# A change to a kernel

A Trainium2 kernel in raw Bass. Each change is traced through the code before it is run; then its result is given, and at the end why.

## The inputs

From the reference program:

~~~python
D_MODEL = 2048
BATCH = 1
SEQ = 256
DEPTH = 2
MIX_WIDTH = D_MODEL
SWA_WIDTH = MIX_WIDTH // 2
DN_WIDTH = MIX_WIDTH - SWA_WIDTH
HEAD_DIM = 64
N_Q_HEADS = SWA_WIDTH // HEAD_DIM
KV_GROUP = 8
N_KV_HEADS = N_Q_HEADS // KV_GROUP
WINDOW = 128
BLOCK = 128
ROPE_THETA = 10000.0
DN_HEAD_DIM = 128
DN_HEADS = DN_WIDTH // DN_HEAD_DIM
CONV_WIDTH = 4
CHUNK = 64
N_EXPERTS = 16
N_GROUPS = 4
EXPERTS_PER_GROUP = N_EXPERTS // N_GROUPS
TOP_K = 2
D_EXPERT = D_MODEL // 4
ALPHA = (2 * DEPTH) ** 0.25
BETA_INIT = (8 * DEPTH) ** -0.25
LN_EPS = 1e-5
RMS_EPS = 1e-6
SWA_KV_DIM = N_KV_HEADS * HEAD_DIM
DN_QKV_DIM = 3 * DN_WIDTH
PROJ_SIZES = (SWA_WIDTH, SWA_KV_DIM, SWA_KV_DIM, DN_QKV_DIM, DN_WIDTH, DN_HEADS, DN_HEADS)
PROJ_DIM = sum(PROJ_SIZES)
kernel_name = "hymba_swa_sink_gdn_grouped_moe_deepnorm"
_drawn_inputs = setup_inputs
def setup_inputs(seed: int = 0) -> dict:
    key = jax.random.key(seed)
    ks = jax.random.split(key, 20)
    f32 = jnp.float32
    def nrm(k, shape, scale):
        return jax.random.normal(k, shape, f32) * scale
    x = nrm(ks[0], (BATCH, SEQ, D_MODEL), 1.0)
    positions = jnp.broadcast_to(jnp.arange(SEQ, dtype=jnp.int32), (BATCH, SEQ))
    w_in = nrm(ks[1], (DEPTH, D_MODEL, PROJ_DIM), D_MODEL ** -0.5)
    attn_sinks = nrm(ks[2], (DEPTH, N_Q_HEADS), 0.5)
    conv_w = nrm(ks[3], (DEPTH, CONV_WIDTH, DN_QKV_DIM), CONV_WIDTH ** -0.5)
    a_log = jnp.log(jax.random.uniform(ks[4], (DEPTH, DN_HEADS), f32, 1.0, 16.0))
    dt = jnp.exp(jax.random.uniform(ks[5], (DEPTH, DN_HEADS), f32, math.log(1e-3), math.log(1e-1)))
    dt_bias = dt + jnp.log(-jnp.expm1(-dt))
    dn_norm_w = 1.0 + nrm(ks[6], (DEPTH, DN_HEAD_DIM), 0.02)
    w_out = nrm(ks[7], (DEPTH, MIX_WIDTH, D_MODEL), MIX_WIDTH ** -0.5 * BETA_INIT)
    ln1_g = 1.0 + nrm(ks[8], (DEPTH, D_MODEL), 0.02)
    ln1_b = nrm(ks[9], (DEPTH, D_MODEL), 0.02)
    router_w = nrm(ks[10], (D_MODEL, N_EXPERTS), D_MODEL ** -0.5)
    router_bias = nrm(ks[11], (N_EXPERTS,), 0.01)
    w_gate = nrm(ks[12], (DEPTH, N_EXPERTS, D_MODEL, D_EXPERT), D_MODEL ** -0.5)
    w_up = nrm(ks[13], (DEPTH, N_EXPERTS, D_MODEL, D_EXPERT), D_MODEL ** -0.5)
    w_down = nrm(ks[14], (DEPTH, N_EXPERTS, D_EXPERT, D_MODEL), D_EXPERT ** -0.5 * BETA_INIT)
    ln2_g = 1.0 + nrm(ks[15], (DEPTH, D_MODEL), 0.02)
    ln2_b = nrm(ks[16], (DEPTH, D_MODEL), 0.02)
    return {"x": x, "positions": positions, "w_in": w_in, "attn_sinks": attn_sinks,
            "conv_w": conv_w, "a_log": a_log, "dt_bias": dt_bias, "dn_norm_w": dn_norm_w,
            "w_out": w_out, "ln1_g": ln1_g, "ln1_b": ln1_b, "router_w": router_w,
            "router_bias": router_bias, "w_gate": w_gate, "w_up": w_up, "w_down": w_down,
            "ln2_g": ln2_g, "ln2_b": ln2_b}
def setup_inputs(seed=0):
    import zlib
    import numpy as np
    out = dict(_drawn_inputs(seed))
    spreads = {}
    factors = {'attn_sinks': 4.108, 'dn_norm_w': 3.969}
    for name, (base, spread) in spreads.items():
        noise = np.random.default_rng([zlib.crc32(name.encode()), seed]).standard_normal(out[name].shape)
        drawn = base * np.exp(spread * noise) if base else spread * noise
        out[name] = jnp.asarray(drawn.astype(out[name].dtype))
    for name, factor in factors.items():
        out[name] = (out[name] * factor).astype(out[name].dtype)
    return out
~~~

## The kernel

This version passes the check below. Parts that the changes do not touch are left out, as marked.

~~~python
from contextlib import ExitStack
import numpy as np
import concourse.bass as bass
from concourse import mybir
F32 = mybir.dt.float32
I32 = mybir.dt.int32
ACT = mybir.ActivationFunctionType
ALU = mybir.AluOpType
AX = mybir.AxisListType
P = 128
WINDOW = 128
HEAD_DIM = 64
ROPE_THETA = 10000.0
LN_EPS = 1e-5
RMS_EPS = 1e-6
N_GROUPS = 4
SLOTS = 64
RING = 6
SIN_LIMIT = 3.1415925
class Signal:
    def __init__(self, sem, per):
        self.sem, self.per = sem, per
    def at(self, turn, n):
        return turn * self.per + n
class Steps:
    def __init__(self, eng, counted, turn):
        self.eng, self.counted, self.turn, self.n = eng, counted, turn, 0
    def do(self, ins):
        self.n += 1
        return ins.then_inc(self.counted.sem, 1)
    def sync(self):
        self.eng.wait_ge(self.counted.sem, self.counted.at(self.turn, self.n))
    def link(self, ins):
        self.do(ins)
        self.sync()
    def close(self):
        if self.counted.per != self.n:
            raise ValueError(f"{self.counted.sem.name} takes {self.n} steps a turn, not {self.counted.per}")
def bc(ap, axis, n):
    ap = ap.unsqueeze(axis)
    shape = list(ap.shape)
    shape[axis] = n
    return ap.to_broadcast(shape)
def trunk(nc, x_in, positions, w_in, attn_sinks, conv_w, a_log, dt_bias, dn_norm_w, w_out, ln1_g, ln1_b,
          router_w, router_bias, w_gate, w_up, w_down, ln2_g, ln2_b, out):
    depth, D, proj_dim = w_in.shape
    T = x_in.shape[1]
    NT = T // P
    KC = D // P
    n_q = attn_sinks.shape[1]
# ... lines 51 to 56 left out
    n_exp = router_w.shape[1]
    F = w_gate.shape[3]
    FC = F // P
    EPG = n_exp // N_GROUPS
    EXTRA = 2 * T // SLOTS
    TURNS = n_exp + EXTRA
    ALPHA = float((2 * depth) ** 0.25)
    HALF = n_dn // 2
    PANEL = 512
    PIECE = 4 * PANEL
# ... lines 67 to 71 left out
    IN_PANELS = [("q", 0), ("q", PANEL), ("kv", off_kv)]
    IN_PANELS += [("dn", off_dn + which * dn_dim + half * PANEL) for half in range(2) for which in range(3)]
    IN_PANELS += [("z", off_z), ("z", off_z + PANEL)]
    N_IN = len(IN_PANELS)
    N_OUT = D // PANEL
    MIX_PIECES = 4 * (N_IN + N_OUT)
    EXP_PIECES = 12
    assert MIX_PIECES % RING == 0 and EXP_PIECES == 2 * RING
    MIX_USES = MIX_PIECES // RING
    LEVELS = P.bit_length() - 1
    N_FLAGS = 3 * n_exp
    ctx = ExitStack()
    with ctx:
        def sb(name, shape, dt=F32):
            return ctx.enter_context(nc.sbuf_tensor(name, shape, dt))
        def signal(name, per):
            return Signal(ctx.enter_context(nc.semaphore(name)), per)
        ring = sb("ring", [P, RING, PIECE])
        x_nat = sb("x_nat", [P, NT, D])
        x_t = sb("x_t", [P, KC * T])
        xT = x_t[:, :].rearrange("p (c t) -> p c t", c=KC)
        mix_acc = sb("mix_acc", [P, KC * T])
        mixT = mix_acc[:, :].rearrange("p (c t) -> p c t", c=KC)
        acc = mix_acc[:, :].rearrange("p (t d) -> p t d", t=NT)
        region_a = sb("region_a", [P, 6144])
        probs = region_a[:, :].rearrange("p (h k) -> p h k", h=n_q)
        def dn_mat(i):
            return region_a[:, i * 1024:(i + 1) * 1024].rearrange("p (t h c) -> p t h c", t=NT, h=HALF)
        decay, l_t, a_t, inv, inv_t, masked = (dn_mat(i) for i in range(6))
        xg_t = region_a[:, 0:1024].rearrange("p (c s) -> p c s", c=KC)
        gate_part = region_a[:, 1024:1536]
        up_part = region_a[:, 1536:2048]
        y_part = region_a[:, 2048:4096]
        act_t = region_a[:, 4096:4352]
        hid_t = region_a[:, 4352:4608].rearrange("p (f s) -> p f s", f=FC)
        scat = region_a[:, 4608:4864].rearrange("p (t c) -> p t c", t=NT)
        pick = region_a[:, 4864:4992].rearrange("p (t s) -> p t s", t=NT)
        pick_gated = region_a[:, 4992:5248].rearrange("p (t s) -> p t s", t=NT)
        region_b = sb("region_b", [P, 6144])
        qkv_t = region_b[:, :].rearrange("p (f w h t) -> p f w h t", f=2, w=3, h=HALF)
        region_cd = sb("region_cd", [P, 2 * NT * q_dim])
        region_c = region_cd[:, 0:NT * q_dim]
        q_rot = region_c[:, :].rearrange("p (t n) -> p t n", t=NT)
        z_act = q_rot
        region_d = region_cd[:, NT * q_dim:]
        q_t = region_d[:, :].rearrange("p (c t) -> p c t", t=T)
        o_nat = region_d[:, :].rearrange("p (t n) -> p t n", t=NT)
        ln_par = region_cd[:, 0:2 * D].rearrange("p (g d) -> p g d", g=2)
        k_rot = sb("k_rot", [P, NT, n_kv, 2, HEAD_DIM])
        v_nat = sb("v_nat", [P, NT, n_kv * HEAD_DIM])
        k_t = sb("k_t", [P, n_kv, T])
        v_rot = sb("v_rot", [P, 2 * PANEL])
        rot_a = v_rot[:, 0:PANEL]
        rot_b = v_rot[:, PANEL:2 * PANEL]
        conv_sq = sb("conv_sq", [P, 4 * PANEL])
        conv_y = conv_sq[:, 0:2 * PANEL].rearrange("p (a c) -> p a c", a=2)
        square = conv_sq[:, 2 * PANEL:].rearrange("p (a c) -> p a c", a=2)
        prob_t = sb("prob_t", [P, 4, 3 * P])
        v_beta = v_rot[:, :].rearrange("p (t h c) -> p t h c", t=NT, h=HALF)
        k_in = conv_y[:, 0, :].rearrange("p (h c) -> p h c", h=HALF)
        k_out = conv_y[:, 1, :].rearrange("p (h c) -> p h c", h=HALF)
        v_new = square[:, :, :].rearrange("p t (h c) -> p t h c", h=HALF)
        def w_t(h):
            return prob_t[:, h // 2, (h % 2) * P:(h % 2 + 1) * P]
        def state(h):
            return prob_t[:, 2 + h // 2, (h % 2) * P:(h % 2 + 1) * P]
        ident = sb("ident", [P, P])
        tri = sb("tri", [P, P])
        tri_strict = sb("tri_strict", [P, P])
# ... lines 141 to 143 left out
        slot_id = sb("slot_id", [P, P])
        fold = sb("fold", [P, SLOTS])
        before = sb("before", [P, EPG, EPG])
# ... lines 147 to 178 left out
        r = sb("r", [P, 10, NT, n_exp])
        cmp_a = sb("cmp_a", [P, NT * N_GROUPS, EPG, EPG])
        cmp_b = sb("cmp_b", [P, NT * N_GROUPS, EPG, EPG])
        gr = sb("gr", [P, 3, NT, N_GROUPS])
        cum = sb("cum", [P, 2, N_FLAGS])
        flags = sb("flags", [P, N_FLAGS])
        route_tmp = sb("route_tmp", [P, 2 * EXTRA * N_FLAGS + EXTRA * n_exp])
        hot = route_tmp[:, 0:EXTRA * N_FLAGS].rearrange("p (j i) -> p j i", j=EXTRA)
        hot_w = route_tmp[:, EXTRA * N_FLAGS:2 * EXTRA * N_FLAGS].rearrange("p (j i) -> p j i", j=EXTRA)
        hot_e = route_tmp[:, 2 * EXTRA * N_FLAGS:].rearrange("p (j e) -> p j e", j=EXTRA)
        ext = sb("ext", [P, 3, EXTRA])
        slot_of = sb("slot_of", [P, NT, TURNS])
        gate_of = sb("gate_of", [P, NT, TURNS])
        turns_f = sb("turns_f", [P, depth + 1])
        turns = sb("turns", [P, depth + 1], I32)
        turn_n = sb("turn_n", [P, 1], I32)
        extra_n = sb("extra_n", [P, depth], I32)
        extra_e = sb("extra_e", [P, EXTRA], I32)
        bank = [ctx.enter_context(nc.psum_tensor(f"bank{i}", [P, PANEL], F32)) for i in range(8)]
        consts = signal("consts", 0)
# ... lines 199 to 275 left out
        member_ready = signal("member_ready", 1)
        rank_done = signal("rank_done", 1)
        route_ready = signal("route_ready", 1)
        route_seen = signal("route_seen", 1)
        moe_open = signal("moe_open", 1)
        act_steps = signal("act_steps", 5)
        dve_steps = signal("dve_steps", 347)
        gather_done = signal("gather_done", 2)
        gather_read = signal("gather_read", 2)
        pick_ready = signal("pick_ready", 1)
        gates_ready = signal("gates_ready", 1)
        gateup_done = signal("gateup_done", 2)
        gate_read = signal("gate_read", 1)
        up_read = signal("up_read", 1)
        scat_put = signal("scat_put", 8)
        scat_added = signal("scat_added", 8)
        scat_t_done = signal("scat_t_done", 1)
        scat_ready = signal("scat_ready", 1)
        fold_done = signal("fold_done", 1)
        silu_ready = signal("silu_ready", 1)
        hid_ready = signal("hid_ready", 1)
        down_done = signal("down_done", 4)
        y_ready = signal("y_ready", 4)
        stored = signal("stored", 0)
        w_in_v = w_in.rearrange("l (k p) n -> l p k n", p=P)
        w_out_v = w_out.rearrange("l (k p) n -> l p k n", p=P)
        w_gate_v = w_gate.rearrange("l e (k p) f -> (l e) p k f", p=P)
        w_up_v = w_up.rearrange("l e (k p) f -> (l e) p k f", p=P)
        w_down_v = w_down.rearrange("l e (f p) d -> (l e) p f d", p=P)
        def piece(n):
            return ring[:, n % RING, :].rearrange("p (k n) -> p k n", k=4)
        exp_slot = [ring[:, n, :] for n in range(RING)]
        exp_slot += [region_b[:, n * PIECE:(n + 1) * PIECE] for n in range(3)]
# ... lines 309 to 311 left out
        def _(pool):
            s = Steps(pool, pool_steps, 0)
            def select(ap, op, fill, base, pattern):
                s.link(pool.affine_select(out=ap, in_=ap, compare_op=op, fill=fill, base=base,
                                          pattern=pattern, channel_multiplier=1))
# ... lines 317 to 361 left out
            s.link(pool.iota(iota_i[:, :], pattern=[[0, 2], [1, SLOTS]], base=0, channel_multiplier=0))
            pool.tensor_copy(slot_id[:, :], iota_i[:, :]).then_inc(consts.sem, 1)
        @block.sync
        def _(sp):
            for t in range(NT):
                sp.dma_start(x_nat[:, t, :], x_in[0, t * P:(t + 1) * P, :]).then_inc(once_loaded.sem, 16)
            with nc.allow_non_contiguous_dma(reason="256 positions, one for each token's partition"):
                sp.dma_start(pos_i[:, :], positions.rearrange("b (t p) -> p (b t)", p=P)).then_inc(once_loaded.sem, 16)
# ... lines 370 to 372 left out
            def load(n, first, src):
                sp.wait_ge(ring_free.sem, first + (n + 1 if n < RING else n + 1 + RING))
                dst = piece(n)
                if src.shape[-1] != PANEL:
                    dst = dst[:, :, 0:src.shape[-1]]
                sp.dma_start(dst, src).then_inc(landed[n % RING].sem, 16)
            def expert(first, le, l=None):
                for j in range(EXP_PIECES):
                    if l is None or j >= RING:
# ... lines 382 to 399 left out
                def row(a):
                    return a[bass.ds(l, 1)].rearrange("a n -> (a n)").partition_broadcast(P)
# ... lines 402 to 440 left out
            for t in range(NT):
                sp.dma_start(out[0, t * P:(t + 1) * P, :], x_nat[:, t, :]).then_inc(stored.sem, 16)
            sp.wait_ge(stored.sem, 16 * NT)
        @block.tensor
        def _(pe):
            pe.wait_ge(consts.sem, 1)
            def transposes(g, src, dst):
                for j in range(4):
                    last = pe.transpose(dst[:, j * P:(j + 1) * P], src(j), ident[:, :])
                return last
            def turn_x(l, rnd):
                for g in range(8):
                    t, c = g // 4, 4 * (g % 4)
                    transposes(g, lambda j: x_nat[:, t, (c + j) * P:(c + j + 1) * P], bank[g])\
                        .then_inc(xt_done.sem, 1)
            with pe.Fori(0, depth) as l:
# ... lines 457 to 459 left out
                def arrived(n, before_):
                    pe.wait_ge(landed[n % RING].sem, (before_ + (n // RING + 1)) * 16)
# ... lines 462 to 539 left out
                def square_sums(half):
                    for u in range(4):
                        n = 4 * half + u
                        pe.wait_ge(square_ready.sem, square_ready.at(l, n + 1))
                        if u >= 2:
                            pe.wait_ge(norm_sqrt.sem, norm_sqrt.at(l, n - 1))
                        pe.matmul(bank[4 + u % 2][:, :], ones[:, :], square[:, n % 2, :], start=True, stop=True)\
                            .then_inc(ss_done.sem, 1)
                pe.wait_ge(score_read.sem, score_read.at(l, n_q))
                square_sums(0)
                panel(6)
# ... lines 551 to 575 left out
                pe.wait_ge(g_ready.sem, g_ready.at(l, 1))
                pe.wait_ge(pv_read.sem, pv_read.at(l, n_q // 2))
                for t in range(NT):
                    pe.matmul(bank[4][:, t * n_dn:(t + 1) * n_dn], tri[:, :], g_nat[:, t, :], start=True, stop=True)
# ... lines 580 to 678 left out
                pe.matmul(bank[5][:, 0:n_exp], tri_strict[:, :], member[:, 0, :], start=True, stop=True)
                pe.matmul(bank[5][:, n_exp:2 * n_exp], tri_strict[:, :], member[:, 1, :], start=True, stop=False)
                pe.matmul(bank[5][:, n_exp:2 * n_exp], ones[:, :], member[:, 0, :], start=False, stop=True)
                pe.matmul(bank[5][:, 2 * n_exp:3 * n_exp], ones[:, :], member[:, 0, :], start=True, stop=False)
                pe.matmul(bank[5][:, 2 * n_exp:3 * n_exp], ones[:, :], member[:, 1, :], start=False, stop=True)\
                    .then_inc(rank_done.sem, 1)
                pe.wait_ge(moe_open.sem, l + 1)
                turns1 = pe.value_load(turns[0:1, bass.ds(l + 1, 1)], min_val=1, max_val=depth * TURNS)
                def gather():
                    for c in range(KC):
                        o = bank[c // 8][:, (c % 8) * SLOTS:(c % 8 + 1) * SLOTS]
                        for t in range(NT):
                            m = pe.matmul(o, x_nat[:, t, c * P:(c + 1) * P], pick[:, t, :],
                                          start=(t == 0), stop=(t == NT - 1))
                        if c % 8 == 7:
                            m.then_inc(gather_done.sem, 1)
                SCAT_BANKS = [0, 1, 4, 5, 6, 7, 3, 4]
                def scatter(i, last=False):
                    for n in range(8):
                        t, c = n // 4, n % 4
                        if n == 6 and not last:
                            pe.wait_ge(up_read.sem, i + 1)
                        if n == 7:
                            pe.wait_ge(scat_added.sem, scat_added.at(i + l, 3))
                        pe.matmul(bank[SCAT_BANKS[n]][:, :], scat[:, t, :], y_part[:, c * PANEL:(c + 1) * PANEL],
                                  start=True, stop=True).then_inc(scat_put.sem, 1)
                pe.wait_ge(pick_ready.sem, turns0 + (l + 1))
                gather()
                with pe.Fori(turns0, turns1) as i:
                    uses_e = pe.snap((l + 1) * MIX_USES + i)
                    def here(j):
                        pe.wait_ge(landed[j].sem, ((uses_e if j < RING else i) + 1) * 16)
                    pe.wait_ge(gather_read.sem, (i + l) * 2 + 2)
                    for w in range(2):
                        if w == 1:
                            pe.wait_ge(scat_ready.sem, i + (l + 1))
                        for j in range(4):
                            n = 4 * w + j
                            here(n)
                            for kk in range(4):
                                k = 4 * j + kk
                                side = k % 2
                                m = pe.matmul(bank[2 + w][side * SLOTS:(side + 1) * SLOTS, :], xg_t[:, k, :],
                                              exp_slot[n][:, kk * PANEL:(kk + 1) * PANEL], start=(k < 2), stop=(k >= KC - 2))
                                if k == 0:
                                    m.then_inc(ring_free.sem, 2 - w)
                            m.then_inc(*((ring_free.sem, 1) if j < 3 else (gateup_done.sem, 1)))
                    pe.wait_ge(y_ready.sem, (i + (l + 1)) * 4)
                    scatter(i)
                    pe.wait_ge(gate_read.sem, i + 1)
                    for w, part in enumerate((gate_part, up_part)):
                        for f in range(FC):
                            m = pe.matmul(bank[2][:, (w * FC + f) * SLOTS:(w * FC + f + 1) * SLOTS],
                                          part[:, f * P:(f + 1) * P], fold[:, :], start=True, stop=True)
                            if w == f == 0:
                                m.then_inc(ring_free.sem, 1)
                    m.then_inc(fold_done.sem, 1)
                    pe.wait_ge(pick_ready.sem, i + (l + 2))
                    pe.wait_ge(scat_added.sem, scat_added.at(i + l, 2))
                    gather()
                    pe.wait_ge(gates_ready.sem, i + 1)
                    pe.wait_ge(scat_added.sem, scat_added.at(i + l, 7))
                    pe.transpose(bank[3][:, 0:P], pick_gated[:, 0, :], ident[:, :])
                    pe.transpose(bank[3][:, P:2 * P], pick_gated[:, 1, :], ident[:, :]).then_inc(scat_t_done.sem, 1)
                    pe.wait_ge(scat_added.sem, scat_added.at(i + l, 8))
                    pe.wait_ge(hid_ready.sem, i + 1)
                    for pair in range(2):
                        for c in range(4):
                            for side in range(2):
                                f = 2 * pair + side
                                if c == 0:
                                    here(8 + f)
                                m = pe.matmul(bank[4 + c][side * SLOTS:(side + 1) * SLOTS, :], hid_t[:, f, :],
                                              exp_slot[8 + f][:, c * PANEL:(c + 1) * PANEL],
                                              start=(pair == 0), stop=(pair == 1))
                                if pair == 1 and c == side == 0:
                                    m.then_inc(ring_free.sem, 2)
                            if pair == 1:
                                m.then_inc(down_done.sem, 1)
                pe.wait_ge(scat_ready.sem, turns1 + (l + 1))
                pe.wait_ge(y_ready.sem, (turns1 + (l + 1)) * 4)
                pe.wait_ge(gather_read.sem, (turns1 + l) * 2 + 2)
                scatter(turns1, last=True)
        @block.scalar
        def _(act):
# ... lines 764 to 767 left out
            with act.Fori(0, depth) as l:
                act.wait_ge(layer_open.sem, l + 1)
                s = Steps(act, act_steps, l)
                def read_x(rnd):
                    for g in range(0, 8, 2):
                        t, c = g // 4, 4 * (g % 4)
                        act.wait_ge(xt_done.sem, xt_done.at(l, 8 * rnd + g + 1))
                        act.activation(xT[:, c:c + 4, t * P:(t + 1) * P],
                                       bank[g][:, :].rearrange("p (c t) -> p c t", c=4), ACT.Copy)\
                            .then_inc(xt_act.sem, 1)
                read_x(0)
                act.wait_ge(ab_dve.sem, ab_dve.at(l, 1))
                act.activation(gates[:, 1], gates[:, 0], ACT.Exp, scale=-1.0).then_inc(ab_act.sem, 1)
                s.do(act.activation(gates[:, 7, 0], a_log_b[:, :], ACT.Exp))
                act.activation(gates[:, 8], gates[:, 9], ACT.Exp, scale=-1.0).then_inc(ab_act.sem, 1)
                act.wait_ge(ab_dve.sem, ab_dve.at(l, 2))
                act.activation(gates[:, 3], gates[:, 2], ACT.Ln).then_inc(ab_act.sem, 1)
# ... lines 785 to 793 left out
                def silu(n):
                    p, b = n // 2, n % 2
                    half, w = p // 3, p % 3
                    act.wait_ge(conv_ready.sem, conv_ready.at(l, n + 1))
                    act.activation(qkv_t[:, half, w, 2 * b:2 * b + 2, :].rearrange("p h t -> p (h t)"),
                                   conv_y[:, n % 2, :], ACT.Silu).then_inc(silu_done.sem, 1)
# ... lines 800 to 884 left out
                def layer_norm(rnd, src):
                    for t in range(NT):
                        n = 2 * rnd + t
                        act.wait_ge(res_ready.sem, res_ready.at(l, rnd + 1))
                        act.activation(ln_s[:, 0, t:t + 1], mean_var[:, t, 1:2], ACT.Sqrt, bias=eps_dn[:, 2:3])\
                            .then_inc(ln_sqrt.sem, 1)
                    for t in range(NT):
                        n = 2 * rnd + t
                        act.wait_ge(ln_fac.sem, ln_fac.at(l, n + 1))
                        act.activation(src[:, t, :], src[:, t, :], ACT.Identity, bias=ln_s[:, 2, t:t + 1],
                                       scale=ln_s[:, 1, t:t + 1]).then_inc(ln_norm.sem, 1)
                layer_norm(0, x_nat)
                act.wait_ge(ln_done.sem, ln_done.at(l, 2))
# ... lines 898 to 901 left out
                act.wait_ge(moe_open.sem, l + 1)
                turns0 = act.value_load(turns[0:1, bass.ds(l, 1)], min_val=0, max_val=depth * TURNS)
                turns1 = act.value_load(turns[0:1, bass.ds(l + 1, 1)], min_val=1, max_val=depth * TURNS)
                def gather_out(n):
                    for b in range(2):
                        act.wait_ge(gather_done.sem, n * 2 + (b + 1))
                        act.activation(xg_t[:, 8 * b:8 * b + 8, :].rearrange("p c s -> p (c s)"), bank[b][:, :],
                                       ACT.Copy).then_inc(gather_read.sem, 1)
                gather_out(turns0 + l)
                with act.Fori(turns0, turns1) as i:
                    act.wait_ge(gateup_done.sem, i * 2 + 1)
                    act.activation(gate_part, bank[2][:, :], ACT.Copy).then_inc(gate_read.sem, 1)
                    act.wait_ge(fold_done.sem, i + 1)
                    act.activation(act_t, bank[2][:, 0:FC * SLOTS], ACT.Silu).then_inc(silu_ready.sem, 1)
                    gather_out(i + (l + 1))
                    act.wait_ge(scat_t_done.sem, i + 1)
                    act.activation(scat[:, :, :].rearrange("p t c -> p (t c)"), bank[3][:, 0:NT * P], ACT.Copy)\
                        .then_inc(scat_ready.sem, 1)
                    for c in range(4):
                        act.wait_ge(down_done.sem, i * 4 + (c + 1))
                        act.activation(y_part[:, c * PANEL:(c + 1) * PANEL], bank[4 + c][:, :], ACT.Copy)\
                            .then_inc(y_ready.sem, 1)
                layer_norm(1, acc)
                s.close()
        @block.vector
        def _(dve):
            tt, ts, stt = dve.tensor_tensor, dve.tensor_scalar, dve.scalar_tensor_tensor
            s = Steps(dve, dve_setup, 0)
            dve.wait_ge(consts.sem, 1)
            dve.wait_ge(once_loaded.sem, 16 * 5)
            s.link(dve.tensor_copy(pos_f[:, :], pos_i[:, :]))
            for t in range(NT):
                s.link(ts(ang[:, 0, t, :], inv_freq[:, :], pos_f[:, t:t + 1], None, ALU.mult))
            big = 1.5 * 2.0 ** 23
            parts = (6.28125, 1.93500518798828125e-3, 3.0199159819e-07)
# ... lines 937 to 950 left out
            with dve.Fori(0, depth) as l:
                dve.wait_ge(layer_open.sem, l + 1)
                s = Steps(dve, dve_steps, l)
                def read_x(rnd):
                    for g in range(1, 8, 2):
                        t, c = g // 4, 4 * (g % 4)
                        dve.wait_ge(xt_done.sem, xt_done.at(l, 8 * rnd + g + 1))
                        dve.tensor_copy(xT[:, c:c + 4, t * P:(t + 1) * P],
                                        bank[g][:, :].rearrange("p (c t) -> p c t", c=4)).then_inc(xt_dve.sem, 1)
# ... lines 960 to 1005 left out
                s.do(ts(gates[:, 5], gates[:, 4], 0.0, None, ALU.max))
                ts(gates[:, 2], gates[:, 1], 1.0, None, ALU.add).then_inc(ab_dve.sem, 1)
                dve.wait_ge(ab_act.sem, ab_act.at(l, 3))
                s.do(ts(gates[:, 8], gates[:, 8], 1.0, None, ALU.add))
# ... lines 1010 to 1022 left out
                s.link(tt(gates[:, 3], gates[:, 3], bc(gates[:, 7, 0, :], 1, NT), ALU.mult))
                ts(g_nat[:, :, :], gates[:, 3], -1.0, None, ALU.mult).then_inc(g_ready.sem, 1)
                def conv(p):
                    half, w = p // 3, p % 3
# ... lines 1027 to 1051 left out
                def normalise(half):
                    for u in range(4):
                        n = 4 * half + u
                        w, b = u // 2, u % 2
                        dve.wait_ge(norm_sqrt.sem, norm_sqrt.at(l, n + 1))
                        ra = (rot_a, rot_b)[n % 2]
                        s.link(dve.reciprocal(ra[:, :], ra[:, :]))
                        v = qkv_t[:, half, w, 2 * b:2 * b + 2, :].rearrange("p h t -> p (h t)")
                        tt(v, v, ra[:, :], ALU.mult).then_inc(normed.sem, 1)
                conv(0)
                for h in range(n_q):
                    dve.wait_ge(score_done.sem, score_done.at(l, h + 1))
                    stt(out=probs[:, h, :], in0=bank[4 + h % 4][:, 0:3 * P], scalar=HEAD_DIM ** -0.5,
                        in1=win_mask[:, :], op0=ALU.mult, op1=ALU.add).then_inc(score_read.sem, 1)
                dve.wait_ge(score_read.sem, score_read.at(l, n_q))
                s.do(dve.tensor_reduce(mx[:, 0, :], probs[:, :, 0:P], AX.X, ALU.max))
                s.do(dve.tensor_reduce(mx[:, 1, :], probs[:, :, P:3 * P], AX.X, ALU.max))
                s.sync()
                s.link(tt(mx[:, :, :], mx[:, :, :], bc(sinks[:, :], 1, NT), ALU.max))
                s.do(tt(sink_e[:, :, :], bc(sinks[:, :], 1, NT), mx[:, :, :], ALU.subtract))
                ts(mx[:, :, :], mx[:, :, :], -1.0, None, ALU.mult).then_inc(max_ready.sem, 1)
                conv(1)
                conv(2)
# ... lines 1075 to 1088 left out
                s.do(dve.tensor_copy(gfac[:, 1, :], gc[:, 1, :]))
                tt(gfac[:, 0, :], gc[:, 2, :], gc[:, 0, :], ALU.subtract).then_inc(gc_dve.sem, 1)
                conv(5)
                dve.wait_ge(gc_act.sem, gc_act.at(l, 1))
# ... lines 1093 to 1095 left out
                def heads(ap, half):
                    return ap[:, half * HALF:(half + 1) * HALF]
                def spread(half, t):
                    s.do(tt(decay[:, t], bc(tri[:, :], 1, HALF), bc(heads(g_nat[:, t, :], half), 2, P), ALU.mult))
                    tt(l_t[:, t], bc(ident[:, :], 1, HALF), bc(heads(beta[:, t, :], half), 2, P), ALU.mult)\
                        .then_inc(spread_ready.sem, 1)
                for half in range(2):
                    if half == 0:
                        dve.wait_ge(pt_done.sem, pt_done.at(l, n_q))
                    else:
                        dve.wait_ge(o1_done.sem, o1_done.at(l, 1))
                    spread(half, 0)
                    spread(half, 1)
                    for t in range(NT):
# ... lines 1110 to 1112 left out
                        s.link(tt(decay[:, t], v4, bc(heads(gc[:, t, :], half), 2, P), ALU.subtract))
                        ts(decay[:, t], decay[:, t], 0.0, None, ALU.min).then_inc(decay_arg.sem, 1)
                        dve.wait_ge(pair_done.sem, pair_done.at(l, n + 1))
                        dve.wait_ge(decay_exp.sem, decay_exp.at(l, n + 1))
# ... lines 1117 to 1131 left out
                    s.do(dve.tensor_copy(inv_t[:, 0], bc(ident[:, :], 1, HALF)))
                    dve.tensor_copy(inv_t[:, 1], bc(ident[:, :], 1, HALF)).then_inc(inv_open.sem, 1)
                    for lev in range(LEVELS):
                        for t in range(NT):
# ... lines 1136 to 1174 left out
                def layer_norm(rnd, src, loaded):
                    for t in range(NT):
                        for c in range(D // PANEL):
                            s.do(dve.bn_stats(stats[:, t, c, :], src[:, t, c * PANEL:(c + 1) * PANEL]))
                    s.sync()
                    s.do(dve.memset(ln_s[:, :, :], 0.0))
                    s.do(dve.bn_aggr(mean_var[:, 0, :], stats[:, 0, :, :]))
                    dve.bn_aggr(mean_var[:, 1, :], stats[:, 1, :, :]).then_inc(res_ready.sem, 1)
                    for t in range(NT):
                        n = 2 * rnd + t
                        dve.wait_ge(ln_sqrt.sem, ln_sqrt.at(l, n + 1))
                        s.link(dve.reciprocal(ln_s[:, 1, t:t + 1], ln_s[:, 0, t:t + 1]))
                        stt(out=ln_s[:, 2, t:t + 1], in0=mean_var[:, t, 0:1], scalar=-1.0,
                            in1=ln_s[:, 1, t:t + 1], op0=ALU.mult, op1=ALU.mult).then_inc(ln_fac.sem, 1)
                    dve.wait_ge(loaded.sem, loaded.at(l, 32))
                    for t in range(NT):
                        n = 2 * rnd + t
                        dve.wait_ge(ln_norm.sem, ln_norm.at(l, n + 1))
                        s.link(tt(x_nat[:, t, :], src[:, t, :], ln_par[:, 0, :], ALU.mult))
                        tt(x_nat[:, t, :], x_nat[:, t, :], ln_par[:, 1, :], ALU.add).then_inc(ln_done.sem, 1)
                layer_norm(0, x_nat, ln1_loaded)
                dve.wait_ge(ln_done.sem, ln_done.at(l, 2))
# ... lines 1197 to 1206 left out
                def ranks(values, n, m, out_ap):
                    mine, other = bc(values, 3, m), bc(values, 2, m)
                    ca, cb = cmp_a[:, 0:n], cmp_b[:, 0:n]
                    s.do(tt(ca, other, mine, ALU.is_gt))
                    s.link(tt(cb, other, mine, ALU.is_equal))
                    s.link(tt(cb, cb, bc(before[:, :, :], 1, n), ALU.mult))
                    s.link(tt(ca, ca, cb, ALU.add))
                    s.link(dve.tensor_reduce(out_ap, ca, AX.X, ALU.add))
                def grouped(ap):
                    return ap.rearrange("p t (g e) -> p (t g) e", e=EPG)
# ... lines 1217 to 1257 left out
                for t in range(NT):
                    h1 = hot_w[:, :, 0:n_exp]
                    s.link(tt(h1, hot_e[:, :, :], bc(slot1[:, t, :], 1, EXTRA), ALU.mult))
                    s.link(dve.tensor_reduce(slot_of[:, t, n_exp:], h1, AX.X, ALU.add))
                    s.link(tt(h1, hot_e[:, :, :], bc(gate[:, t, :], 1, EXTRA), ALU.mult))
                    s.link(dve.tensor_reduce(gate_of[:, t, n_exp:], h1, AX.X, ALU.add))
                    s.link(tt(slot_of[:, t, n_exp:], slot_of[:, t, n_exp:], ext[:, 1, :], ALU.subtract))
                    s.link(ts(slot_of[:, t, n_exp:], slot_of[:, t, n_exp:], -1.0, None, ALU.add))
                s.link(ts(turn_n[:, :], ext[:, 2, 0:1], float(n_exp), None, ALU.add))
                s.link(ts(ext[:, 2, 0:1], ext[:, 2, 0:1], turns_f[:, 0:1], float(n_exp), ALU.add, ALU.add))
                s.do(dve.tensor_copy(turns_f[:, 0:1], ext[:, 2, 0:1]))
                dve.memset(scat[:, :, :], 0.0).then_inc(scat_ready.sem, 1)
                dve.memset(y_part, 0.0).then_inc(y_ready.sem, 4)
                s.link(dve.tensor_copy(turns[:, bass.ds(l + 1, 1)], ext[:, 2, 0:1]))
                dve.sem_inc(route_ready.sem, 1)
                dve.sem_inc(moe_open.sem, 1)
                turns0 = dve.value_load(turns[0:1, bass.ds(l, 1)], min_val=0, max_val=depth * TURNS)
                turns1 = dve.value_load(turns[0:1, bass.ds(l + 1, 1)], min_val=1, max_val=depth * TURNS)
                n_turns = dve.value_load(turn_n[0:1, 0:1], min_val=n_exp, max_val=TURNS - 1)
                def pick_tokens(col):
                    for t in range(NT):
                        m = ts(pick[:, t, :], slot_id[:, 0:SLOTS], slot_of[:, t, bass.ds(col, 1)], None, ALU.is_equal)
                    return m
                def pick_gates(col):
                    for t in range(NT):
                        m = ts(pick_gated[:, t, :], slot_id[:, :], slot_of[:, t, bass.ds(col, 1)],
                               gate_of[:, t, bass.ds(col, 1)], ALU.is_equal, ALU.mult)
                    return m
                def add_scattered(i):
                    for n in range(8):
                        t, c = n // 4, n % 4
                        dve.wait_ge(scat_put.sem, scat_put.at(i + l, n + 1))
                        a = acc[:, t, c * PANEL:(c + 1) * PANEL]
                        tt(a, bank[[0, 1, 4, 5, 6, 7, 3, 4][n]][:, :], a, ALU.add).then_inc(scat_added.sem, 1)
                pick_tokens(0).then_inc(pick_ready.sem, 1)
                with dve.Fori(0, n_turns) as turn:
                    i = dve.snap(turns0 + turn)
                    dve.wait_ge(gateup_done.sem, i * 2 + 2)
                    dve.tensor_copy(up_part, bank[3][:, :]).then_inc(up_read.sem, 1)
                    pick_tokens(turn + 1).then_inc(pick_ready.sem, 1)
                    pick_gates(turn).then_inc(gates_ready.sem, 1)
                    add_scattered(i)
                    dve.wait_ge(fold_done.sem, i + 1)
                    dve.wait_ge(silu_ready.sem, i + 1)
                    tt(hid_t[:, :, :].rearrange("p f s -> p (f s)"), bank[2][:, FC * SLOTS:2 * FC * SLOTS], act_t,
                       ALU.mult).then_inc(hid_ready.sem, 1)
                add_scattered(turns1)
                dve.wait_ge(scat_added.sem, scat_added.at(turns1 + l, 8))
                layer_norm(1, acc, ln2_loaded)
                dve.wait_ge(ln_done.sem, ln_done.at(l, 4))
                dve.sem_inc(layer_open.sem, 1)
                s.close()
_INS = ["x", "positions", "w_in", "attn_sinks", "conv_w", "a_log", "dt_bias", "dn_norm_w", "w_out", "ln1_g",
        "ln1_b", "router_w", "router_bias", "w_gate", "w_up", "w_down", "ln2_g", "ln2_b"]
def kernel(**inputs):
# ... lines 1313 to 1318 left out
    for name in _INS:
        a = _np.ascontiguousarray(inputs[name])
        arrays[f"in_{name}_dram"] = a
        args.append(nc.dram_tensor(f"in_{name}_dram", a.shape, _mybir.dt.from_np(a.dtype), kind="ExternalInput").ap())
    shape = tuple(inputs["x"].shape)
    args.append(nc.dram_tensor("out_0_dram", shape, _mybir.dt.float32, kind="ExternalOutput").ap())
# ... lines 1325 to 1328 left out
~~~

## The check

Each version is built for the chip and then run in the instruction-level simulator with its race detector on. The run must end, and the outputs must be finite and agree with the reference within bounds. A version can fail by a data race, a semaphore race, a deadlock, NaN or inf, wrong values, a read of memory that it has not written, or a refusal by the build. The simulator fills memory that was never written with NaN and refuses most reads of bytes that still belong to an earlier tile. The race detector takes semaphore waits and drains, with what follows from them, as order. Queue order serves between TensorE's matmuls and transposes, except in the row-tile case below; on another engine it does not order a compute instruction's write after an earlier compute instruction's read, whatever the distance. It also counts as data races, when nothing orders them, two engines on one PSUM bank and 32-partition quadrant, reads included; two matmuls from different row tiles of one tiling mode into one bank and quadrant; and two Pool instructions in which different Q7 cores both read or both write the same 16 partitions, the cores being counted from each operand's start partition. A wait on an engine's compute instruction covers its earlier compute instructions. Most reads of SBUF or PSUM bytes last written under another tensor's name are refused, padding included.

## Change 1, to the kernel above

~~~diff
--- before.py
+++ after.py
@@ -3,6 +3,7 @@
 import concourse.bass as bass
 from concourse import mybir
 F32 = mybir.dt.float32
+F32R = mybir.dt.float32r
 I32 = mybir.dt.int32
 ACT = mybir.ActivationFunctionType
 ALU = mybir.AluOpType
@@ -93,20 +94,23 @@
         mix_acc = sb("mix_acc", [P, KC * T])
         mixT = mix_acc[:, :].rearrange("p (c t) -> p c t", c=KC)
         acc = mix_acc[:, :].rearrange("p (t d) -> p t d", t=NT)
-        region_a = sb("region_a", [P, 6144])
-        probs = region_a[:, :].rearrange("p (h k) -> p h k", h=n_q)
+        region_a = sb("region_a", [P, 7168])
+        region_a_at = nc.sbuf_base - 4 * 7168
+        probs = region_a[:, 0:6144].rearrange("p (h k) -> p h k", h=n_q)
         def dn_mat(i):
             return region_a[:, i * 1024:(i + 1) * 1024].rearrange("p (t h c) -> p t h c", t=NT, h=HALF)
         decay, l_t, a_t, inv, inv_t, masked = (dn_mat(i) for i in range(6))
-        xg_t = region_a[:, 0:1024].rearrange("p (c s) -> p c s", c=KC)
-        gate_part = region_a[:, 1024:1536]
-        up_part = region_a[:, 1536:2048]
-        y_part = region_a[:, 2048:4096]
-        act_t = region_a[:, 4096:4352]
-        hid_t = region_a[:, 4352:4608].rearrange("p (f s) -> p f s", f=FC)
-        scat = region_a[:, 4608:4864].rearrange("p (t c) -> p t c", t=NT)
-        pick = region_a[:, 4864:4992].rearrange("p (t s) -> p t s", t=NT)
-        pick_gated = region_a[:, 4992:5248].rearrange("p (t s) -> p t s", t=NT)
+        gate_part = region_a[:, 0:512]
+        up_part = region_a[:, 512:1024]
+        act_t = region_a[:, 1024:1280]
+        hid_t = region_a[:, 1280:1536].rearrange("p (f s) -> p f s", f=FC)
+        pick = region_a[:, 1536:1792].rearrange("p (t s) -> p t s", t=NT)
+        y_hi = nc.alloc_sbuf_tensor_at("y_hi", [P, D], F32R, offset=region_a_at + 4 * 1792)
+        y_lo = nc.alloc_sbuf_tensor_at("y_lo", [P, D], F32R, offset=region_a_at + 4 * (1792 + D))
+        scat_rows = nc.alloc_sbuf_tensor_at("scat_rows", [P, NT * P], F32R,
+                                            offset=region_a_at + 4 * (1792 + 2 * D))
+        scat = scat_rows[:, :].rearrange("p (t c) -> p t c", t=NT)
+        assert 1792 + 2 * D + NT * P <= 7168
         region_b = sb("region_b", [P, 6144])
         qkv_t = region_b[:, :].rearrange("p (f w h t) -> p f w h t", f=2, w=3, h=HALF)
         region_cd = sb("region_cd", [P, 2 * NT * q_dim])
@@ -117,6 +121,8 @@
         q_t = region_d[:, :].rearrange("p (c t) -> p c t", t=T)
         o_nat = region_d[:, :].rearrange("p (t n) -> p t n", t=NT)
         ln_par = region_cd[:, 0:2 * D].rearrange("p (g d) -> p g d", g=2)
+        slot_gate = sb("slot_gate", [P, 1])
+        gate_col = sb("gate_col", [P, NT])
         k_rot = sb("k_rot", [P, NT, n_kv, 2, HEAD_DIM])
         v_nat = sb("v_nat", [P, NT, n_kv * HEAD_DIM])
         k_t = sb("k_t", [P, n_kv, T])
@@ -127,6 +133,7 @@
         conv_y = conv_sq[:, 0:2 * PANEL].rearrange("p (a c) -> p a c", a=2)
         square = conv_sq[:, 2 * PANEL:].rearrange("p (a c) -> p a c", a=2)
         prob_t = sb("prob_t", [P, 4, 3 * P])
+        xg_t = prob_t[:, :, :].rearrange("p a c -> p (a c)")[:, 0:KC * SLOTS].rearrange("p (c s) -> p c s", c=KC)
         v_beta = v_rot[:, :].rearrange("p (t h c) -> p t h c", t=NT, h=HALF)
         k_in = conv_y[:, 0, :].rearrange("p (h c) -> p h c", h=HALF)
         k_out = conv_y[:, 1, :].rearrange("p (h c) -> p h c", h=HALF)
@@ -182,7 +189,7 @@
         gr = sb("gr", [P, 3, NT, N_GROUPS])
         cum = sb("cum", [P, 2, N_FLAGS])
         flags = sb("flags", [P, N_FLAGS])
-        route_tmp = sb("route_tmp", [P, 2 * EXTRA * N_FLAGS + EXTRA * n_exp])
+        route_tmp = prob_t[:, :, :].rearrange("p a c -> p (a c)")[:, 0:2 * EXTRA * N_FLAGS + EXTRA * n_exp]
         hot = route_tmp[:, 0:EXTRA * N_FLAGS].rearrange("p (j i) -> p j i", j=EXTRA)
         hot_w = route_tmp[:, EXTRA * N_FLAGS:2 * EXTRA * N_FLAGS].rearrange("p (j i) -> p j i", j=EXTRA)
         hot_e = route_tmp[:, 2 * EXTRA * N_FLAGS:].rearrange("p (j e) -> p j e", j=EXTRA)
@@ -283,18 +290,17 @@
         gather_done = signal("gather_done", 2)
         gather_read = signal("gather_read", 2)
         pick_ready = signal("pick_ready", 1)
-        gates_ready = signal("gates_ready", 1)
         gateup_done = signal("gateup_done", 2)
         gate_read = signal("gate_read", 1)
         up_read = signal("up_read", 1)
         scat_put = signal("scat_put", 8)
         scat_added = signal("scat_added", 8)
-        scat_t_done = signal("scat_t_done", 1)
         scat_ready = signal("scat_ready", 1)
         fold_done = signal("fold_done", 1)
         silu_ready = signal("silu_ready", 1)
         hid_ready = signal("hid_ready", 1)
         down_done = signal("down_done", 4)
+        hi_ready = signal("hi_ready", 4)
         y_ready = signal("y_ready", 4)
         stored = signal("stored", 0)
         w_in_v = w_in.rearrange("l (k p) n -> l p k n", p=P)
@@ -684,24 +690,28 @@
                     .then_inc(rank_done.sem, 1)
                 pe.wait_ge(moe_open.sem, l + 1)
                 turns1 = pe.value_load(turns[0:1, bass.ds(l + 1, 1)], min_val=1, max_val=depth * TURNS)
-                def gather():
+                def gather(added=None):
                     for c in range(KC):
+                        if c == 8 and added is not None:
+                            pe.wait_ge(scat_added.sem, added)
                         o = bank[c // 8][:, (c % 8) * SLOTS:(c % 8 + 1) * SLOTS]
                         for t in range(NT):
-                            m = pe.matmul(o, x_nat[:, t, c * P:(c + 1) * P], pick[:, t, :],
+                            m = pe.matmul(o, x_nat[:, t, c * P:(c + 1) * P], pick[:, t, 0:SLOTS],
                                           start=(t == 0), stop=(t == NT - 1))
                         if c % 8 == 7:
                             m.then_inc(gather_done.sem, 1)
-                SCAT_BANKS = [0, 1, 4, 5, 6, 7, 3, 4]
+                SCAT_BANKS = [1, 4, 5, 6, 7, 3, 1, 4]
                 def scatter(i, last=False):
                     for n in range(8):
                         t, c = n // 4, n % 4
-                        if n == 6 and not last:
+                        if n == 5 and not last:
                             pe.wait_ge(up_read.sem, i + 1)
-                        if n == 7:
-                            pe.wait_ge(scat_added.sem, scat_added.at(i + l, 3))
-                        pe.matmul(bank[SCAT_BANKS[n]][:, :], scat[:, t, :], y_part[:, c * PANEL:(c + 1) * PANEL],
-                                  start=True, stop=True).then_inc(scat_put.sem, 1)
+                        if n >= 6:
+                            pe.wait_ge(scat_added.sem, scat_added.at(i + l, n - 5))
+                        pe.matmul(bank[SCAT_BANKS[n]][:, :], scat[:, t, :], y_hi[:, c * PANEL:(c + 1) * PANEL],
+                                  start=True, stop=False)
+                        pe.matmul(bank[SCAT_BANKS[n]][:, :], scat[:, t, :], y_lo[:, c * PANEL:(c + 1) * PANEL],
+                                  start=False, stop=True).then_inc(scat_put.sem, 1)
                 pe.wait_ge(pick_ready.sem, turns0 + (l + 1))
                 gather()
                 with pe.Fori(turns0, turns1) as i:
@@ -709,9 +719,12 @@
                     def here(j):
                         pe.wait_ge(landed[j].sem, ((uses_e if j < RING else i) + 1) * 16)
                     pe.wait_ge(gather_read.sem, (i + l) * 2 + 2)
+                    for t in range(NT):
+                        pe.transpose(bank[0][:, t * P:(t + 1) * P], pick[:, t, :], ident[:, :])
+                    for t in range(NT):
+                        pe.matmul(bank[0][:, NT * P:NT * P + 1], pick[:, t, :], gate_col[:, t:t + 1],
+                                  start=(t == 0), stop=(t == NT - 1))
                     for w in range(2):
-                        if w == 1:
-                            pe.wait_ge(scat_ready.sem, i + (l + 1))
                         for j in range(4):
                             n = 4 * w + j
                             here(n)
@@ -723,6 +736,7 @@
                                 if k == 0:
                                     m.then_inc(ring_free.sem, 2 - w)
                             m.then_inc(*((ring_free.sem, 1) if j < 3 else (gateup_done.sem, 1)))
+                    pe.wait_ge(scat_ready.sem, i + (l + 1))
                     pe.wait_ge(y_ready.sem, (i + (l + 1)) * 4)
                     scatter(i)
                     pe.wait_ge(gate_read.sem, i + 1)
@@ -734,12 +748,8 @@
                                 m.then_inc(ring_free.sem, 1)
                     m.then_inc(fold_done.sem, 1)
                     pe.wait_ge(pick_ready.sem, i + (l + 2))
-                    pe.wait_ge(scat_added.sem, scat_added.at(i + l, 2))
-                    gather()
-                    pe.wait_ge(gates_ready.sem, i + 1)
-                    pe.wait_ge(scat_added.sem, scat_added.at(i + l, 7))
-                    pe.transpose(bank[3][:, 0:P], pick_gated[:, 0, :], ident[:, :])
-                    pe.transpose(bank[3][:, P:2 * P], pick_gated[:, 1, :], ident[:, :]).then_inc(scat_t_done.sem, 1)
+                    pe.wait_ge(scat_ready.sem, i + (l + 2))
+                    gather(scat_added.at(i + l, 7))
                     pe.wait_ge(scat_added.sem, scat_added.at(i + l, 8))
                     pe.wait_ge(hid_ready.sem, i + 1)
                     for pair in range(2):
@@ -911,16 +921,18 @@
                 with act.Fori(turns0, turns1) as i:
                     act.wait_ge(gateup_done.sem, i * 2 + 1)
                     act.activation(gate_part, bank[2][:, :], ACT.Copy).then_inc(gate_read.sem, 1)
+                    act.wait_ge(scat_put.sem, scat_put.at(i + l, 8))
+                    act.activation(slot_gate[:, :], bank[0][:, NT * P:NT * P + 1], ACT.Copy)
+                    act.activation(scat_rows[:, :], bank[0][:, 0:NT * P], ACT.Copy).then_inc(scat_ready.sem, 1)
                     act.wait_ge(fold_done.sem, i + 1)
                     act.activation(act_t, bank[2][:, 0:FC * SLOTS], ACT.Silu).then_inc(silu_ready.sem, 1)
                     gather_out(i + (l + 1))
-                    act.wait_ge(scat_t_done.sem, i + 1)
-                    act.activation(scat[:, :, :].rearrange("p t c -> p (t c)"), bank[3][:, 0:NT * P], ACT.Copy)\
-                        .then_inc(scat_ready.sem, 1)
                     for c in range(4):
                         act.wait_ge(down_done.sem, i * 4 + (c + 1))
-                        act.activation(y_part[:, c * PANEL:(c + 1) * PANEL], bank[4 + c][:, :], ACT.Copy)\
-                            .then_inc(y_ready.sem, 1)
+                        if c == 0:
+                            act.wait_ge(scat_ready.sem, i + (l + 2))
+                        act.activation(y_hi[:, c * PANEL:(c + 1) * PANEL], bank[4 + c][:, :], ACT.Copy,
+                                       scale=slot_gate[:, 0:1]).then_inc(hi_ready.sem, 1)
                 layer_norm(1, acc)
                 s.close()
         @block.vector
@@ -1267,7 +1279,8 @@
                 s.link(ts(ext[:, 2, 0:1], ext[:, 2, 0:1], turns_f[:, 0:1], float(n_exp), ALU.add, ALU.add))
                 s.do(dve.tensor_copy(turns_f[:, 0:1], ext[:, 2, 0:1]))
                 dve.memset(scat[:, :, :], 0.0).then_inc(scat_ready.sem, 1)
-                dve.memset(y_part, 0.0).then_inc(y_ready.sem, 4)
+                dve.memset(y_hi[:, :], 0.0)
+                dve.memset(y_lo[:, :], 0.0).then_inc(y_ready.sem, 4)
                 s.link(dve.tensor_copy(turns[:, bass.ds(l + 1, 1)], ext[:, 2, 0:1]))
                 dve.sem_inc(route_ready.sem, 1)
                 dve.sem_inc(moe_open.sem, 1)
@@ -1275,32 +1288,32 @@
                 turns1 = dve.value_load(turns[0:1, bass.ds(l + 1, 1)], min_val=1, max_val=depth * TURNS)
                 n_turns = dve.value_load(turn_n[0:1, 0:1], min_val=n_exp, max_val=TURNS - 1)
                 def pick_tokens(col):
-                    for t in range(NT):
-                        m = ts(pick[:, t, :], slot_id[:, 0:SLOTS], slot_of[:, t, bass.ds(col, 1)], None, ALU.is_equal)
-                    return m
-                def pick_gates(col):
-                    for t in range(NT):
-                        m = ts(pick_gated[:, t, :], slot_id[:, :], slot_of[:, t, bass.ds(col, 1)],
-                               gate_of[:, t, bass.ds(col, 1)], ALU.is_equal, ALU.mult)
+                    dve.tensor_copy(gate_col[:, :], gate_of[:, :, bass.ds(col, 1)].rearrange("p t a -> p (t a)"))
+                    for t in range(NT):
+                        m = ts(pick[:, t, :], slot_id[:, :], slot_of[:, t, bass.ds(col, 1)], None, ALU.is_equal)
                     return m
                 def add_scattered(i):
                     for n in range(8):
                         t, c = n // 4, n % 4
                         dve.wait_ge(scat_put.sem, scat_put.at(i + l, n + 1))
                         a = acc[:, t, c * PANEL:(c + 1) * PANEL]
-                        tt(a, bank[[0, 1, 4, 5, 6, 7, 3, 4][n]][:, :], a, ALU.add).then_inc(scat_added.sem, 1)
+                        tt(a, bank[[1, 4, 5, 6, 7, 3, 1, 4][n]][:, :], a, ALU.add).then_inc(scat_added.sem, 1)
                 pick_tokens(0).then_inc(pick_ready.sem, 1)
                 with dve.Fori(0, n_turns) as turn:
                     i = dve.snap(turns0 + turn)
                     dve.wait_ge(gateup_done.sem, i * 2 + 2)
                     dve.tensor_copy(up_part, bank[3][:, :]).then_inc(up_read.sem, 1)
                     pick_tokens(turn + 1).then_inc(pick_ready.sem, 1)
-                    pick_gates(turn).then_inc(gates_ready.sem, 1)
                     add_scattered(i)
                     dve.wait_ge(fold_done.sem, i + 1)
                     dve.wait_ge(silu_ready.sem, i + 1)
                     tt(hid_t[:, :, :].rearrange("p f s -> p (f s)"), bank[2][:, FC * SLOTS:2 * FC * SLOTS], act_t,
                        ALU.mult).then_inc(hid_ready.sem, 1)
+                    for c in range(4):
+                        dve.wait_ge(hi_ready.sem, i * 4 + (c + 1))
+                        cols = slice(c * PANEL, (c + 1) * PANEL)
+                        stt(out=y_lo[:, cols], in0=bank[4 + c][:, :], scalar=slot_gate[:, 0:1], in1=y_hi[:, cols],
+                            op0=ALU.mult, op1=ALU.subtract).then_inc(y_ready.sem, 1)
                 add_scattered(turns1)
                 dve.wait_ge(scat_added.sem, scat_added.at(turns1 + l, 8))
                 layer_norm(1, acc, ln2_loaded)
~~~

### Trace

1. The hunks, in order.
- `F32R` is added.
- `region_a` grows to 7168 columns. `gate_part`, `up_part`, `act_t`, `hid_t` and `pick` (now [P, 2, 128]) move to columns 0..1792. `y_hi`, `y_lo` and `scat_rows` are new float32r tensors placed at offsets inside `region_a`. `y_part` and `pick_gated` go.
- `slot_gate` [P,1] and `gate_col` [P,2] are new.
- `xg_t` and `route_tmp` become views of `prob_t`.
- `gates_ready` and `scat_t_done` go; `hi_ready` (4 a turn) comes.
- PE: `gather` takes a wait at c == 8. The scatter banks become [1,4,5,6,7,3,1,4], with two float32r matmuls each.
- PE: two transposes and a gate matmul go into bank 0 at the top of a turn. The `scat_ready` waits move, and the bank 3 transposes go.
- ACT: it copies bank 0 into `slot_gate` and `scat_rows`, and writes `y_hi` with a scale.
- DVE: memsets of `y_hi` and `y_lo`; `pick_tokens` writes `gate_col`; `y_lo` is computed and raises `y_ready`.

2. Placement. `region_a_at = nc.sbuf_base - 4 * 7168` is taken straight after the allocation, so it is meant as the start of `region_a`. Then `y_hi` covers columns 1792..3840, `y_lo` 3840..5888 and `scat_rows` 5888..6144. All three lie inside `probs = region_a[:, 0:6144]` and the `dn_mat` views: `l_t` 1024..2048, `a_t`, `inv`, `inv_t`, and `masked` 5120..6144. Columns 6144..7168 are unused. Growth is 4096 bytes plus two small tensors, less the old `route_tmp` of 896 × 4 = 3584 bytes, which is small.

3. Are bytes read under the wrong name? DVE memsets all three new tensors before the MoE's first read of them. In layer 1 the printed `stt(out=probs[:, h, :], ...)` writes all 16 × 384 = 6144 columns under `region_a` before `tensor_reduce` reads them. That closes the read side for `probs`; part of the `dn_mat` code is left out. The aliasing does make bytes 1792..6144 shared between float32r matmul operands and plain fp32 writers.

4. `prob_t` views. `xg_t` needs 16 × 64 = 1024 and `route_tmp` needs 2·8·48 + 8·16 = 896 of 1536 columns. The last `hot_w` and `hot_e` reads are linked steps that come before `moe_open`. ACT's `gather_out` follows `act.wait_ge(moe_open.sem, l + 1)`, so the two uses are ordered.

5. Bank 0, with l = 0 and turns0 = 0. The first `gather()` writes banks 0 and 1, and ACT raises `gather_read` to 2. PE waits for `(i + l) * 2 + 2` = 2 before the transposes. They fill columns 0..256 and the gate matmul fills column 256, with `start` on t = 0 clearing bits only. ACT reads bank 0 after `scat_put` ≥ 8, which PE raises later in its queue. The next `gather` waits for `scat_ready` ≥ `i + l + 2` = 2, which is the memset's 1 plus ACT's copy, and that wait also covers the `slot_gate` copy. For i = 5 the values are 12, 48 and 7, in the same pattern. Bank 0 is ordered.

6. Scatter banks.
- n = 0 writes bank 1, whose ACT read is covered by `gather_read`.
- n = 1..4 write banks 4..7, last read by ACT (`y_hi`) and DVE (`y_lo`) of turn i−1. `y_ready` ≥ (i+l+1)·4 is DVE's last `stt`, which followed `hi_ready`.
- n = 5 writes bank 3 after `up_read` ≥ i+1.
- n = 6 (bank 1) waits for add 1, and n = 7 (bank 4) waits for add 2; those are the adds of n = 0 and n = 1.
- The gather's bank 1 half waits for add 7 (n = 6), and the down matmuls wait for add 8.
- The next up matmul into bank 3 follows add 8 in PE's queue, so the dropped `scat_ready` wait at w == 1 is not needed.
- The last `scatter(turns1, last=True)` has the same waits.

7. Counts. `scat_ready` gains 1 per layer and 1 per turn, and `y_ready` gains 4 per layer and 4 per turn. `hi_ready` has no per-layer term, and its wait `i * 4 + c + 1` has none either. The added DVE instructions are not `s` steps, so 347 stands. There is no cycle: ACT's `scat_put` wait needs `up_read` and adds 1 and 2, and DVE reaches these without `fold_done` or `silu_ready`.

8. SBUF hazards.
- `gate_col` and `pick` are rewritten after `gateup_done` ≥ 2i+2, later in PE's queue than their reads. PE reads them after `pick_ready`, which covers the earlier copy.
- `scat_rows` is rewritten after `scat_put` 8.
- Does the `slot_gate` rewrite in turn i pass the reads of turn i−1? `scat_put` 8 follows PE's `y_ready` wait, which follows DVE's reads and, through `hi_ready`, ACT's scale reads. It does not pass them.
- ACT's own read as `scale` waits for `scat_ready` ≥ i+l+2.
- On banks 4..7, DVE reads bank 4+c only after `hi_ready` for c, while ACT has moved to another bank.
- `y_hi` and `y_lo` are rewritten after `down_done`, which comes after the scatter.

No race appears.

9. Values. `slot_id` repeats 0..63 twice, so `pick` has both halves, as `pick_gated` did. The gate matmul gives each slot row its token's gate. `y_hi + y_lo` equals gate × PSUM, less the rounding of `y_lo`, and `scat` is 0/1. The arithmetic agrees with the old form.

10. Operand legality, where float32r is new. `dve.memset(scat...)`, `dve.memset(y_hi...)` and `dve.memset(y_lo...)` now write float32r destinations. The DVE `stt` reads `y_hi` as float32r and writes float32r. The scatter matmuls read float32r operands whose bytes `probs` and `dn_mat` also write as plain fp32 (step 3). The Trainium skill's page "DMA: Bandwidth & Descriptors" treats a float32r destination as a cast, so the type is not a mere relabelling of fp32. The Trainium skill does not say whether a VectorE memset can produce float32r, or whether such an operand may share bytes with fp32 writers. This suspicion stays open, and the build would meet it before any simulation.

11. Weighing. Banks, semaphores, counts and values close on printed lines. Two points stay open. One is the new dtype on the memsets and aliased operands, a build matter that would be met first and on every schedule. The other is the cross-name aliasing, which could give a refused read in left-out code. Were the version to pass, the riskiest access would be the `slot_gate` rewrite, closed by `act.wait_ge(scat_put.sem, scat_put.at(i + l, 8))`. The forecast is a refusal by the build over the float32r operands, held with moderate confidence, and a pass is the next most likely result.

Verdict before the run: the build refuses it (chance of passing: 38 in 100).

### Result

The version was refused by the build.

~~~text
AssertionError: memset: ap has dtype dt.float32r, which MEMSET cannot write (the compiler back end fails NEFF generation with NCC_IXCG864, an ISA check); memset a float32 bitcast of the access pattern instead, ap.bitcast(dt.float32), which fills it with the constant's float32 bits (a float32r matmul truncates the low 12 mantissa bits of whatever the tile holds)
  line 1338, in kernel: trunk(nc, *args)
  line 938, in trunk: @block.vector
  line 1281, in _: dve.memset(scat[:, :, :], 0.0).then_inc(scat_ready.sem, 1)
~~~

## Trying a fix

Step 10 found this: the message's `memset`, `dt.float32r` and kernel line 1281 name `dve.memset(scat[:, :, :], 0.0)`, whose destination the change made float32r. The next two memsets, of `y_hi` and `y_lo`, repeat the slip, so all three need a float32 bitcast.

~~~diff
--- before.py
+++ after.py
@@ -1279,7 +1279,7 @@
                 s.link(ts(ext[:, 2, 0:1], ext[:, 2, 0:1], turns_f[:, 0:1], float(n_exp), ALU.add, ALU.add))
                 s.do(dve.tensor_copy(turns_f[:, 0:1], ext[:, 2, 0:1]))
-                dve.memset(scat[:, :, :], 0.0).then_inc(scat_ready.sem, 1)
-                dve.memset(y_hi[:, :], 0.0)
-                dve.memset(y_lo[:, :], 0.0).then_inc(y_ready.sem, 4)
+                dve.memset(scat_rows[:, :].bitcast(F32), 0.0).then_inc(scat_ready.sem, 1)
+                dve.memset(y_hi[:, :].bitcast(F32), 0.0)
+                dve.memset(y_lo[:, :].bitcast(F32), 0.0).then_inc(y_ready.sem, 4)
                 s.link(dve.tensor_copy(turns[:, bass.ds(l + 1, 1)], ext[:, 2, 0:1]))
                 dve.sem_inc(route_ready.sem, 1)
~~~

The three memsets fill the same bytes through float32 patterns, and zero survives the truncation that a float32r matmul applies. Instruction counts, semaphore totals and space stay as they were. The first refusal may have hidden another one: the float32r output of `stt`, or a read of `region_a` bytes last written as `y_hi`, `y_lo` or `scat_rows` in left-out code. The banks and waits close on the printed lines, so a pass is more likely than not. Chance of passing: 70 in 100.

The patched version passed the check.

The run confirms that, with the three `bitcast(F32)` destinations, the version passes; the patched version was not run on a chip. All three memsets were changed in one run, so the need for the `y_hi` and `y_lo` bitcasts was not tested alone. The patch cures the fault and gives up no overlap and no part of the change. Declaring the tensors float32, with float32r views for the other accesses, was untested.

## Why change 1 failed

The rule comes from the message: MEMSET cannot write an access pattern of that dtype. In the passing kernel `scat` and `y_part` were slices of the float32 `region_a`, which made their memsets legal. The change gave the storage a new dtype, and it reached the unchanged `scat` line through the view of `scat_rows`. The builder asserts at the first such memset it traces.

On a chip. The build refuses this version, so no program exists and nothing reaches a chip.

The trace in hindsight. Step 10 decided it: it named the three memsets with float32r destinations, though it left the rule open. Step 3 is false in "bytes 1792..6144": these are columns, bytes 7168..24576 from the start of `region_a`. Step 6 is false in saying that `scatter(turns1, last=True)` has the same waits: `if n == 5 and not last` skips the `up_read` wait there, and bank 3 is ordered by the earlier wait for add 8 in the last turn. The result settles the memset doubt. The second doubt, float32r operands sharing bytes with the fp32 writers of `probs` and `dn_mat`, stands unchanged in the patched version, as does the `stt` that reads `y_hi` and writes `y_lo`, so the check accepts both. Step 2 assumed what `nc.sbuf_base` means, and step 3 rested partly on left-out `dn_mat` code.

To carry over. When a change gives a tensor the dtype float32r, list every instruction that writes it, unchanged lines that reach it through a view included; the builder refuses a `memset` on such a destination.
